# A change to a kernel

A Trainium2 kernel in raw Bass. Each change is traced through the code before it is run; then its result is given, and at the end why.

## The inputs

From the reference program:

~~~python
D_MODEL = 1024
BATCH = 1
SEQ = 256
DEPTH = 2
GRID_W = 64
CTX_LEN = 256
N_MIXERS = 2
N_ATT_LAYERS = (DEPTH + 1) // 2
N_MLSTM_LAYERS = DEPTH // 2
ATT_HEADS = 8
ATT_KV_HEADS = 2
ATT_GROUP = ATT_HEADS // ATT_KV_HEADS
ATT_HEAD_DIM = D_MODEL // ATT_HEADS
ROPE_PAIRS_PER_AXIS = ATT_HEAD_DIM // 4
ROPE_THETA = 10000.0
Q_BLOCK = 128
MLSTM_HEADS = 4
MLSTM_V_DIM = D_MODEL // MLSTM_HEADS
MLSTM_QK_DIM = MLSTM_V_DIM // 2
MLSTM_CONV_W = 3
MLSTM_CHUNK = 64
D_FF = 2816
N_MOD = 9
DEEPNORM_ALPHA = (2.0 * DEPTH) ** 0.25
DEEPNORM_BETA = (8.0 * DEPTH) ** -0.25
LN_EPS = 1e-5
RMS_EPS = 1e-6
DEPTH_2 = 1
N_HEADS = 8
HEAD_DIM = 64
V_DIM = 2 * HEAD_DIM
QK_WIDTH = N_HEADS * 2 * HEAD_DIM
ATTN_WIDTH = N_HEADS * V_DIM
SUBLN_EPS = 1e-5
LRU_WIDTH = D_MODEL
LRU_BLOCKS = 16
LRU_BLOCK_W = LRU_WIDTH // LRU_BLOCKS
CONV_WIDTH = 4
LRU_C = 8.0
N_GROUPS = 4
EXPERTS_PER_GROUP = 8
N_EXPERTS = N_GROUPS * EXPERTS_PER_GROUP
TOP_K_INNER = 2
EXPERT_FF = 512
ROUTER_BIAS_SCALE = 0.01
def setup_inputs(seed=0):
    out = dict(first_inputs(seed))
    for name, value in second_inputs(seed + 1).items():
        if name != "x":
            out[name + "_2"] = value
    return out
def setup_inputs(seed=0):
    import zlib
    import numpy as np
    out = dict(_drawn_inputs(seed))
    spreads = {}
    factors = {'att_q_gain': 8.0,
     'att_k_gain': 8.0,
     'ml_conv_b': 8.0,
     'ml_norm_g': 8.0,
     'lam_q1_2': 8.0,
     'b_rg_2': 26.897,
     'b_ig_2': 5.445,
     'b_rt_group_2': 15.097,
     'b_rt_expert_2': 9.683,
     'g_ple_2': 6.895}
    for name, (base, spread) in spreads.items():
        noise = np.random.default_rng([zlib.crc32(name.encode()), seed]).standard_normal(out[name].shape)
        drawn = base * np.exp(spread * noise) if base else spread * noise
        out[name] = __import__('jax').numpy.asarray(drawn.astype(out[name].dtype))
    for name, factor in factors.items():
        out[name] = (out[name] * factor).astype(out[name].dtype)
    return out
~~~

## The kernel

This version passes the check below. Parts that the changes do not touch are left out, as marked.

~~~python
from contextlib import ExitStack
import numpy as np
import concourse.bass as bass
from concourse import mybir
P = 128
D = 1024
KD = D // P
SEQ = 256
CTX = 256
TOK = SEQ + CTX
FF = 2816
FFB = FF // P
HALF_A, HALF_B = 12, 10
# ... lines 14 to 21 stand in the diff
ALPHA = (2.0 * 2) ** 0.25
LN_EPS, RMS_EPS, SUBLN_EPS = 1e-5, 1e-6, 1e-5
# ... lines 24 to 26 left out
LAM_INIT = 0.8 - 0.6
LRU_C = 8.0
# ... lines 29 to 36 stand in the diff
FIRST = {}
_n = 0
for _name, _count in PLAN:
    FIRST[_name] = (_n, _n + _count)
# ... lines 41 to 48 left out
VEC_AT = {}
_n = 0
for _name, _count in VECTORS:
    VEC_AT[_name] = _n
# ... lines 53 to 71 left out
class Signal:
    def __init__(self, sem):
        self.sem, self.n = sem, 0
# ... lines 75 to 81 stand in the diff
            return ctx.enter_context(nc.sbuf_tensor(name, shape, dt))
        def sig(name):
            return Signal(ctx.enter_context(nc.semaphore(name)))
        raw = sb("raw", [P, RING, TILE])
        whi = sb("whi", [P, RING, TILE], F32R)
        wlo = sb("wlo", [P, RING, TILE], F32R)
# ... lines 88 to 90 left out
        work = sb("work", [P, 12, TOK])
        tmp = sb("tmp", [P, 4, TOK])
        vec = sb("vec", [P, N_VEC - START_VEC])
        const = sb("const", [P, KEPT_CONST])
        mods = sb("mods", [P, 2, 2, N_MOD, KD])
        ones_one = sb("ones_one", [P, SEQ])
        ratio = sb("ratio", [P, SEQ])
# ... lines 98 to 103 stand in the diff
        def ps(i):
            return bank[i // 2][:, i % 2, :]
# ... lines 106 to 113 left out
        ident = cst("ident", 128)
# ... lines 115 to 118 left out
        lo_done = ctx.enter_context(nc.semaphore("lo_done"))
        tile_used = ctx.enter_context(nc.semaphore("tile_used"))
# ... lines 121 to 164 left out
        def split_next(act, n, slot, turn):
            if isinstance(n, int) and n + RING >= TILES:
                act.wait_ge(tile_used, n + 1)
                return
            split_hi(act, n + RING, slot, turn + 1)
        def plain_splits(act, t0, t1):
            each_tile(act, t0, t1, lambda n, slot, turn, _: split_next(act, n, slot, turn))
        def mm3(pe, out, w_hi, w_lo, x_hi, x_lo, start):
            pe.matmul(out, w_hi, x_hi, start=start, stop=False, skip_group_check=True)
            pe.matmul(out, w_hi, x_lo, start=False, stop=False, skip_group_check=True)
            return pe.matmul(out, w_lo, x_hi, start=False, stop=True, skip_group_check=True)
        def c_unit(pe, n, slot, outs, cols=slice(0, TOK), ready=None, start=True, shared=False):
            tile_ready(pe, n, shared)
            for b in range(2):
                for k in range(KD):
                    if ready is not None and b == 0:
                        ready(k)
                    at = slice(k * 256 + b * P, k * 256 + b * P + P)
                    last = mm3(pe, outs[b], whi[:, slot, at], wlo[:, slot, at],
                               xm[:, 0, k, cols], xm[:, 1, k, cols], start and k == 0)
            last.then_inc(tile_used, 1)
        def t_unit(pe, n, slot, outs, blocks, fresh):
            pe.wait_ge(lo_done, n + 1)
            for t in range(blocks):
                at = slice(t * P, t * P + P)
                for k in range(KD):
                    w = slice(k * 256, k * 256 + 256)
                    start = k == 0 and t % 2 == 0 if fresh else k == 0
                    last = mm3(pe, outs[t], xm[:, 0, k, at], xm[:, 1, k, at],
                               whi[:, slot, w], wlo[:, slot, w], start)
            last.then_inc(tile_used, 1)
        def d_unit(pe, n, slot, outs, xs, first, signal=None, shared=False):
            tile_ready(pe, n, shared)
            def one(kk, ko):
                at = slice(kk * D + ko * P, kk * D + ko * P + P)
                x_hi, x_lo = xs(kk)
                width = x_hi.shape[-1]
# ... lines 202 to 213 left out
            last.then_inc(tile_used, 1)
        def d_outs(width):
# ... lines 216 to 221 stand in the diff
        mean_done, cent, squared, var_step, std_done = (sig("mean_done"), sig("cent"), sig("squared"),
                                                        sig("var_step"), sig("std_done"))
        rstd_done, normed = sig("rstd_done"), sig("normed")
        vlink, slink, tlink = sig("vlink"), sig("slink"), sig("tlink")
        def linked(eng, link):
            def run(ins):
                ins.then_inc(link.sem, 1)
                link.n += 1
                eng.wait_ge(link.sem, link.n)
            return run
        class Modulated:
# ... lines 233 to 236 left out
            def act(self, act):
                for k in range(KD):
                    if k >= 2:
                        act.wait_ge(xm_r.sem, self.r + k - 1)
                    for s in range(self.s):
                        at = slice(s * SEQ, s * SEQ + SEQ)
                        nc.scalar.activation(tmp[:, k % 2, at], h[:, k, at], ACT.Identity,
                                             bias=mod(self.layer, self.part, s, k),
                                             scale=mod(self.layer, self.part + 1, s, k)).then_inc(xm_f.sem, 1)
            def dve(self, dve):
                w = slice(0, self.width)
                for k in range(KD):
                    dve.wait_ge(xm_f.sem, self.f + self.s * (k + 1))
                    nc.vector.tensor_copy(xm[:, 0, k, w], tmp[:, k % 2, w]).then_inc(xm_h.sem, 1)
                    dve.wait_ge(xm_h.sem, self.h + k + 1)
                    nc.vector.tensor_tensor(xm[:, 1, k, w], tmp[:, k % 2, w], xm[:, 0, k, w].bitcast(F32),
                                            ALU.subtract).then_inc(xm_r.sem, 1)
# ... lines 254 to 353 left out
        def stage(t0, t1, tensor, vector, scalar):
            with nc.Block(no_gpsimd_drain=True) as block:
                @block.sync
                def _(sp):
                    load_tiles(sp, min(t0 + 2 * RING, TILES), min(t1 + 2 * RING, TILES))
                @block.gpsimd
                def _(pool):
                    split_lo(pool, min(t0 + RING, TILES), min(t1 + RING, TILES))
                @block.scalar
                def _(act):
                    scalar(act)
                @block.vector
                def _(dve):
                    vector(dve)
                @block.tensor
                def _(pe):
                    tensor(pe)
        params_in, silu_c_done, ada_used, row_done = sig("params_in"), sig("silu_c_done"), sig("ada_used"), sig("row_done")
        rows_out, rows_in, turned, masks_done = sig("rows_out"), sig("rows_in"), sig("turned"), sig("masks_done")
        start_vec = tmp[:, 3, 0:START_VEC]
        rows = work[:, :, :].rearrange("p a b -> p (a b)").rearrange("p (g n) -> p g n", g=2)
        with nc.Block(no_gpsimd_drain=True) as block:
            @block.sync
            def _(sp):
                for slot in range(RING):
                    sp.dma_start(raw[:, slot, :], stream[slot]).then_inc(landed[slot], 16)
                with sp.Fori(1, ADA_TILES // RING) as i:
                    for slot in range(RING):
                        sp.wait_ge(ada_used.sem, (i - 1) * RING + slot + 1)
                        sp.dma_start(raw[:, slot, :], stream[i * RING + slot]).then_inc(landed[slot], 16)
                for slot in range(RING):
                    sp.wait_ge(ada_used.sem, ADA_TILES - RING + slot + 1)
                    sp.dma_start(raw[:, slot, :], stream[ADA_TILES + slot]).then_inc(landed[slot], 16)
                for slot in range(RING):
                    sp.wait_ge(lo_done, slot + 1)
                    sp.dma_start(raw[:, slot, :], stream[ADA_TILES + RING + slot]).then_inc(landed[slot], 16)
# ... lines 390 to 394 left out
            def _(act):
                act.dma_start(start_vec, vec_d[:, 0:START_VEC]).then_inc(params_in.sem, 16)
                act.wait_ge(params_in.sem, 16)
                nc.scalar.activation(silu_c[:, :, :].rearrange("p k s -> p (k s)"), start_vec[:, 0:16], ACT.Silu)\
                    .then_inc(silu_c_done.sem, 1)
                act.dma_start(vec[:, :], vec_d[:, START_VEC:N_VEC]).then_inc(params_in.sem, 16)
                act.dma_start(const[:, :], const_d[:, 0:KEPT_CONST]).then_inc(params_in.sem, 16)
                act.dma_start(h[:, :, :], x_d).then_inc(params_in.sem, 16)
                for g in range(ADA_TILES // ADA_GROUP):
# ... lines 404 to 411 stand in the diff
                    nc.scalar.copy(whi[:, n, :], raw[:, n, :]).then_inc(hi_done, 1)
            @block.vector
            def _(dve):
# ... lines 415 to 439 stand in the diff
                def ada(g, slot):
# ... lines 441 to 450 left out
                with pe.Fori(1, ADA_TILES // RING) as i:
                    for slot in range(RING):
                        turn16 = i * 16 + 16
# ... lines 454 to 462 stand in the diff
            mx = Modulated(layer, part, width)
            w = slice(0, width)
            parts = []
# ... lines 466 to 474 left out
            def tensor(pe):
                for i, (g0, g1, d1, ag, hf, hh, hr, rs) in enumerate(parts):
# ... lines 477 to 481 left out
                    if i == 1:
                        pe.wait_ge(res.sem, parts[0][-1].r + KD * parts[0][-1].s)
# ... lines 484 to 488 left out
                    for d in range(g1, d1):
                        pe.wait_ge(hid_r.sem, hr + (g1 - g0))
# ... lines 491 to 507 left out
            def vector(dve):
                mx.dve(dve)
                dve.wait_ge(xm_a.sem, mx.a + KD)
                for i, (g0, g1, d1, ag, hf, hh, hr, rs) in enumerate(parts):
                    if i == 1:
                        dve.wait_ge(tile_used, parts[0][2])
                    def up(n, slot, turn, u, ag=ag, hf=hf, hh=hh, hr=hr):
# ... lines 515 to 518 left out
                        at = slice(u, u + 1) if isinstance(u, int) else bass.ds(u, 1)
# ... lines 520 to 522 left out
                        nc.vector.tensor_tensor(hid[:, 1, at, w], work[:, 3 + slot:4 + slot, w],
                                                hid[:, 0, at, w].bitcast(F32), ALU.subtract).then_inc(hid_r.sem, 1)
                    each_tile(dve, g0, g1, up)
                    if i == 1:
                        dve.wait_ge(res.sem, parts[0][-1].r + KD * parts[0][-1].s)
# ... lines 528 to 535 left out
        v_of = [hid[:, a, 10:12, :].rearrange("p a b -> p (a b)").rearrange("p (t c) -> p t c", t=4) for a in range(2)]
# ... lines 537 to 539 left out
        head_std, head_r = sig("head_std"), sig("head_r")
        def attention_in():
            t0, t1 = FIRST["att_in"]
# ... lines 543 to 559 stand in the diff
                        if j >= 1:
                            pe.wait_ge(head_std.sem, b_std + j)
# ... lines 562 to 567 stand in the diff
                        pe.wait_ge(rope_in.sem, 16)
# ... lines 569 to 574 left out
            def scalar(act):
# ... lines 576 to 587 stand in the diff
                        nc.scalar.activation(work[:, 2:4, :], pair(2)[:, :, :], ACT.Sqrt, bias=eps[:, 1:2], scale=1.0 / P)\
                            .then_inc(head_std.sem, 1)
            def vector(dve):
# ... lines 591 to 593 left out
                for u in range(5):
                    gain = v("q_gain") if u < 4 else v("k_gain")
                    dst = [q_of[a][:, 2 * u:2 * u + 2, :] if u < 4 else k_of[a] for a in range(2)]
# ... lines 597 to 609 left out
                    for b in range(2):
                        run(nc.vector.tensor_tensor(work[:, 4 + b, 0:SEQ], work[:, 7, b * 256:b * 256 + 256],
                                                    work[:, 6, b * 256:b * 256 + 256], ALU.add))
# ... lines 613 to 619 stand in the diff
            stage(t0, t1, tensor, vector, scalar)
        row_max, exp_done, prob_done, prob_t, prob_s, pv_done, o_done = (
            sig("row_max"), sig("exp_done"), sig("prob_done"), sig("prob_t"), sig("prob_s"), sig("pv_done"), sig("o_done"))
        score_done = sig("score_done")
        def attention_core():
            items = [(hd, s) for hd in range(8) for s in range(2)]
            n_items = len(items)
# ... lines 627 to 633 stand in the diff
                hd, s = items[i]
# ... lines 635 to 638 left out
                for q in range(2):
                    at = slice(s * SEQ + q * P, s * SEQ + q * P + P)
# ... lines 641 to 643 left out
            def tensor(pe):
                scores(pe, 0)
# ... lines 646 to 651 stand in the diff
                        if i >= 1:
                            pe.wait_ge(prob_s.sem, b_ps + i)
                        for b in range(k0, k1):
                            for q in range(2):
                                at = (b - k0) * 256 + q * P
# ... lines 657 to 673 stand in the diff
                return [xm[:, a, 6:8, :].rearrange("p a b -> p (a b)") for a in range(2)]
            def scalar(act):
                for i, (hd, s) in enumerate(items):
# ... lines 677 to 680 left out
                    for q in range(2):
                        nc.scalar.activation(work[:, 2 * (i % 2) + q, kk], ps(2 * (i % 2) + q)[:, kk], ACT.Exp,
# ... lines 683 to 688 stand in the diff
                    s = items[i][1]
# ... lines 690 to 696 left out
                for i, (hd, s) in enumerate(items):
# ... lines 698 to 706 left out
                        .then_inc(prob_done.sem, 1)
# ... lines 708 to 735 stand in the diff
                           d == t0, d_block if d == t1 - 1 else None)
                ln.pe(pe)
            def scalar(act):
                plain_splits(act, t0, t1)
# ... lines 740 to 749 stand in the diff
        flat_hid = [hid[:, a, :, :].rearrange("p a b -> p (a b)") for a in range(2)]
        mk = [flat_hid[a][:, 0:4 * TOK].rearrange("p (h t) -> p h t", h=4) for a in range(2)]
        mv = [flat_hid[a][:, 4 * TOK:12 * TOK].rearrange("p (t c) -> p t c", t=4) for a in range(2)]
        q_raw = work[:, 0:2, :].rearrange("p a b -> p (a b)").rearrange("p (h t) -> p h t", h=4)
        o_gate = work[:, 2:6, :].rearrange("p a b -> p (a b)").rearrange("p (k t) -> p k t", k=KD)
# ... lines 755 to 758 left out
        def mlstm_in():
# ... lines 760 to 805 left out
            def vector(dve):
# ... lines 807 to 830 left out
                for j in range(4):
# ... lines 832 to 853 left out
                    if j < 2:
                        dve.wait_ge(conv_act.sem, j + 1)
                        dst = [mk[a][:, 2 * j:2 * j + 2, :] for a in range(2)]
                        run(nc.vector.tensor_copy(dst[0], work[:, 8:10, :]))
                        run(nc.vector.tensor_tensor(dst[1], work[:, 8:10, :], dst[0].bitcast(F32), ALU.subtract))
                for j in range(4):
                    u = 5 + j
                    dve.wait_ge(tile_used, t0 + u + 1)
                    vv = pair(u % 4)[:, :, :].rearrange("p a (t c) -> p (a t) c", c=256)
                    dst = [mv[a][:, :, j * 256:j * 256 + 256] for a in range(2)]
                    run(nc.vector.tensor_copy(dst[0], vv))
                    nc.vector.tensor_tensor(dst[1], vv, dst[0].bitcast(F32), ALU.subtract).then_inc(ml_evac.sem, 1)
            stage(t0, t1, tensor, vector, scalar)
        cols_turned, spread, ml_args, ml_exp, ml_prob, ml_turned, ml_split, ml_num, ml_var, ml_std, ml_hn, ml_hnt, ml_out = (
            sig(n) for n in ("cols_turned", "spread", "ml_args", "ml_exp", "ml_prob", "ml_turned", "ml_split", "ml_num",
# ... lines 869 to 878 stand in the diff
            gcol = tmp[:, 3, 0:256]
            def row(hd, back):
                return hd + 32 * back
            def tensor(pe):
# ... lines 883 to 887 left out
                def front(i):
                    hd, t = items[i]
# ... lines 890 to 898 left out
                    at = slice(t * P, t * P + P)
                    mm3(pe, ps(i % 2), mq[0][:, hd, at], mq[1][:, hd, at], mk[0][:, hd, :], mk[1][:, hd, :], True)\
                        .then_inc(score_done.sem, 1)
                def middle(i):
                    pe.wait_ge(ml_prob.sem, i + 1)
                    if i >= 1:
                        pe.wait_ge(ml_split.sem, i)
# ... lines 906 to 919 stand in the diff
                    pe.wait_ge(ml_hn.sem, i + 1)
                    if i >= 1:
                        pe.wait_ge(ml_out.sem, i)
                    for b in range(2):
                        last = pe.transpose(ps(7)[:, b * P:b * P + P], tmp[:, 0, b * P:b * P + P], ident)
                    last.then_inc(ml_hnt.sem, 1)
                front(0)
# ... lines 927 to 932 stand in the diff
                back_end(n_items - 1)
            def scalar(act):
                act.dma_start(tmp[0:GATE_ROWS, 1:3, :].rearrange("p a b -> p (a b)"),
                              const_d[0:GATE_ROWS, CONST_AT["select"]:CONST_AT["slots"]]).then_inc(select_in.sem, 16)
                act.wait_ge(cols_ready.sem, 1)
                for i in range(n_items + 1):
                    if i < n_items:
                        hd, t = items[i]
# ... lines 941 to 945 left out
                    if i >= 1:
# ... lines 947 to 952 stand in the diff
                run(nc.vector.tensor_tensor(mq[1], q_raw, mq[0].bitcast(F32), ALU.subtract))
# ... lines 954 to 957 left out
                def args(i):
                    hd, t = items[i]
                    dve.wait_ge(spread.sem, hd + 1)
# ... lines 961 to 967 left out
                def probs(i):
                    hd, t = items[i]
# ... lines 970 to 983 left out
                    nc.vector.scalar_tensor_tensor(out=work[:, 8, :], in0=work[:, 8, :], scalar=small[:, 4:5],
                                                   in1=work[:, 9, :], op0=ALU.mult, op1=ALU.add).then_inc(ml_prob.sem, 1)
                def split(i):
                    dve.wait_ge(ml_turned.sem, i + 1)
                    if i >= 1:
                        dve.wait_ge(ml_num.sem, i)
# ... lines 990 to 996 stand in the diff
                    dve.wait_ge(ml_std.sem, i + 1)
# ... lines 998 to 1000 left out
                    nc.vector.tensor_scalar(tmp[:, 0, 0:256], num, small[:, 18:19], small[:, 21:22], ALU.subtract, ALU.mult)\
                        .then_inc(ml_hn.sem, 1)
                def gated(i):
                    hd, t = items[i]
# ... lines 1005 to 1012 left out
                    last.then_inc(ml_out.sem, 1)
                args(0)
                for i in range(n_items):
                    probs(i)
                    if i + 1 < n_items:
                        args(i + 1)
                    split(i)
                    if i >= 1:
# ... lines 1021 to 1027 stand in the diff
        r8 = work[:, 4:8, :].rearrange("p a b -> p (a b)").rearrange("p (k t) -> p k t", k=KD)
        i8 = work[:, 8:12, :].rearrange("p a b -> p (a b)").rearrange("p (k t) -> p k t", k=KD)
        t8 = tmp[:, :, :].rearrange("p a b -> p (a b)").rearrange("p (k t) -> p k t", k=KD)
# ... lines 1031 to 1037 left out
        def lru_in():
            t0, t1 = FIRST["lru_in"]
            rms = RmsNorm("g_mix")
            def tensor(pe):
# ... lines 1042 to 1050 left out
                pe.wait_ge(lo_done, n + 1)
                for kb in range(KD):
# ... lines 1053 to 1055 left out
                    for g in range(2):
                        at = slice((2 * kb + g) * P, (2 * kb + g) * P + P)
# ... lines 1058 to 1271 left out
                def output(i):
                    dve.wait_ge(s["df_std"], i + 1)
                    run(nc.vector.reciprocal(ratio[:, :], sq_buf[:, :]))
                    nc.vector.scalar_tensor_tensor(out=h[:, i, spare], in0=ps(5)[:, 0:256], scalar=sub_gain,
                                                   in1=ratio[:, :], op0=ALU.mult, op1=ALU.mult).then_inc(s["df_out"], 1)
# ... lines 1277 to 1351 left out
        before = work[:, 11, 0:P]
# ... lines 1353 to 1765 left out
        def ple():
# ... lines 1767 to 1779 left out
            def scalar(act):
# ... lines 1781 to 1783 left out
                for u in range(4):
                    n = t0 + 1 + u
                    split_next(act, n, n % RING, (n + ADA_TILES) // RING)
                    act.wait_ge(tile_used, n + 1)
                    nc.scalar.activation(g8[:, 2 * u:2 * u + 2, :],
                                         ps(u).rearrange("p (a b) -> p a b", a=2), ACT.Sigmoid).then_inc(ple_gate.sem, 1)
            def vector(dve):
# ... lines 1791 to 1796 left out
                for k in range(KD):
# ... lines 1798 to 1800 left out
                    nc.vector.tensor_tensor(h[:, k, lat], h[:, k, lat], g8[:, k, :], ALU.add).then_inc(res.sem, 1)
            stage(t0, t1, tensor, vector, scalar)
        def last_norm():
            rms = RmsNorm("g_final")
            def scalar(act):
                rms.act(act)
                act.wait_ge(out_ready.sem, 1)
                act.dma_start(out_d, work[:, 0:KD, lat]).then_inc(out_sent.sem, 16)
# ... lines 1809 to 1812 left out
            stage(TILES, TILES, rms.pe, vector, scalar)
# ... lines 1814 to 1825 stand in the diff
        diff_attention()
# ... lines 1827 to 1835 left out
def pack_stream(a):
    out = np.zeros((ADA_TILES + TILES, P, TILE), np.float32)
    n = 0
    def add(tile):
# ... lines 1840 to 1842 left out
    def columns(w, first=0, count=None):
        for c in range(first, first + (count or w.shape[1] // 256)):
            add(column_tile(w, slice(c * 256, c * 256 + 256)))
# ... lines 1846 to 1848 left out
    def gate_up(w_gate, w_up, j):
        at = slice(j * P, j * P + P)
        add(column_tile(np.concatenate([w_gate[:, at], w_up[:, at]], axis=1), slice(0, 256)))
    def ffn(w_in, w_out):
        for first, count in ((0, HALF_A), (HALF_A, HALF_B)):
            for j in range(first, first + count):
# ... lines 1855 to 1864 stand in the diff
    w = a["ml_w_in"][0]
    gates = np.zeros((D, 256), np.float32)
    gates[:, 0:4], gates[:, 32:36] = w[:, 3072:3076], w[:, 3080:3084]
    gates[:, 128:132], gates[:, 160:164] = w[:, 3076:3080], w[:, 3084:3088]
    columns(gates)
    columns(w, 2, 2)
# ... lines 1871 to 1876 stand in the diff
    columns(w, 12, 4)
    columns(w, 16, 4)
    block = np.zeros((P, KD, 2, P), np.float32)
    for g, name in enumerate(("w_rg_2", "w_ig_2")):
        for b in range(16):
            at = slice(b % 2 * 64, b % 2 * 64 + 64)
# ... lines 1883 to 1917 left out
    parts = {
        "c": np.stack([a["c"][0], a["c_ctx"]], 1).reshape(KD, P, 2).transpose(1, 0, 2).reshape(P, 16),
        "ada_b": blocks(a["ada_b"]), "ln_g": blocks(a["ln_g"]), "ln_b": blocks(a["ln_b"]),
        "q_gain": blocks(a["att_q_gain"]), "k_gain": blocks(a["att_k_gain"]),
        "ml_conv_w": blocks(a["ml_conv_w"]), "ml_conv_b": blocks(a["ml_conv_b"]), "ml_norm_g": blocks(a["ml_norm_g"]),
        "gate_b": gates(a["ml_gate_b"][0]),
# ... lines 1924 to 1930 left out
def pack_constants():
# ... lines 1932 to 1937 left out
    for hd in range(4):
        select[hd, hd], select[32 + hd, 4 + hd] = 1.0, 1.0
    parts = {
# ... lines 1941 to 1946 left out
def kernel(**inputs):
# ... lines 1948 to 1950 left out
    arrays = {
# ... lines 1952 to 1954 left out
        "x_t": np.ascontiguousarray(np.concatenate([a["x"][0], a["ctx"][0]]).T.reshape(KD, P, TOK).transpose(1, 0, 2)),
        "p_t": np.ascontiguousarray(a["p_2"][0, 0].T.reshape(2, P, SEQ).transpose(1, 0, 2)),
# ... lines 1957 to 1965 stand in the diff
~~~

## The check

Each version is built for the chip and then run in the instruction-level simulator with its race detector on. The run must end, and the outputs must be finite and agree with the reference within bounds. A version can fail by a data race, a semaphore race, a deadlock, NaN or inf, wrong values, a read of memory that it has not written, or a refusal by the build. The simulator fills memory that was never written with NaN and refuses most reads of bytes that still belong to an earlier tile. The race detector takes semaphore waits and drains, with what follows from them, as order. Queue order serves between TensorE's matmuls and transposes, except in the row-tile case below; on another engine it does not order a compute instruction's write after an earlier compute instruction's read, whatever the distance. It also counts as data races, when nothing orders them, two engines on one PSUM bank and 32-partition quadrant, reads included; two matmuls from different row tiles of one tiling mode into one bank and quadrant; and two Pool instructions in which different Q7 cores both read or both write the same 16 partitions, the cores being counted from each operand's start partition. A wait on an engine's compute instruction covers its earlier compute instructions. Most reads of SBUF or PSUM bytes last written under another tensor's name are refused, padding included.

## Change 1, to the kernel above

~~~diff
--- before.py
+++ after.py
@@ -14,8 +14,9 @@
 TILE = 2048
 RING = 3
 N_MOD = 9
-ADA_TILES = 2 * N_MOD * D // 256
 ADA_GROUP = 12
+ADA_TILES = 2 * ADA_GROUP
+LATE_GROUPS = 4
 EXPERTS, GROUPS, PER_GROUP, EFF = 32, 4, 8, 512
 FEW = 128
 FFN_TILES = FFB + FFB // 2
@@ -29,8 +30,8 @@
 MASKED = -1e30
 GELU_C = (2.0 / np.pi) ** 0.5
 PLAN = [
-    ("ffn00", FFN_TILES), ("att_in", 6), ("att_out", 4), ("ffn01", FFN_TILES),
-    ("ffn10", FFN_TILES), ("ml_in", 13), ("ml_out", 4), ("ffn11", FFN_TILES),
+    ("ffn00", FFN_TILES), ("att_in", 6 + ADA_GROUP), ("att_core", 2 * ADA_GROUP), ("att_out", 4), ("ffn01", FFN_TILES),
+    ("ffn10", FFN_TILES), ("ml_in", 13), ("ml_core", ADA_GROUP), ("ml_out", 4), ("ffn11", FFN_TILES),
     ("lru_in", 9), ("qkv", 12), ("gates_ab", 8), ("lru_br", 4), ("attn_br", 4), ("w_out", 4),
     ("router", 1), ("experts", EXPERTS * 6), ("ple", 5),
 ]
@@ -75,7 +76,7 @@
     def take(self, k):
         self.n += k
         return self.n - k
-def program(nc, stream, vec_d, const_d, x_d, p_d, ada_d, out_d):
+def program(nc, stream, vec_d, const_d, x_d, p_d, ada_d, late_d, out_d):
     ctx = ExitStack()
     with ctx:
         def sb(name, shape, dt=F32):
@@ -98,6 +99,7 @@
         sq_buf = sb("sq_buf", [P, SEQ])
         eps = sb("eps", [P, 3])
         silu_c = sb("silu_c", [P, KD, 2])
+        split_c = sb("split_c", [P, KD, 4], F32R)
         small = sb("small", [P, 64])
         idx8 = sb("idx8", [P, 2, 2, 8], U32)
         bank = [ctx.enter_context(nc.psum_tensor(f"bank{i}", [P, 2, 512], F32)) for i in range(4)]
@@ -216,6 +218,64 @@
             if width == TOK:
                 return [ps(ko) for ko in range(KD)]
             return [ps(4 + ko // 2)[:, ko % 2 * SEQ:ko % 2 * SEQ + SEQ] for ko in range(KD)]
+        late_copied, late_in, late_sum, late_added = (
+            sig(n) for n in ("late_copied", "late_in", "late_sum", "late_added"))
+        late_stored = [sig(f"late_stored{b}") for b in range(2)]
+        def late_unit(pe, n, i, out):
+            if i >= 1:
+                pe.wait_ge(late_copied.sem, i)
+            pe.wait_ge(lo_done, n + 1)
+            for k in range(KD):
+                at = slice(k * 256, k * 256 + 256)
+                for w in (whi, wlo):
+                    last = pe.matmul(out[0:4, 0:256], split_c[:, k, :], w[:, n % RING, at],
+                                     start=(k == 0 and w is whi), stop=(k == KD - 1 and w is wlo))
+            last.then_inc(tile_used, 1)
+        def late_rows(act, n, i, out, buffers):
+            act.wait_ge(tile_used, n + 1)
+            if i >= 2:
+                act.wait_ge(late_stored[i % 2].sem, 16 * (i // 2))
+            b = slice(i % 2 * 256, i % 2 * 256 + 256)
+            nc.scalar.copy(buffers[0:4, b], out[0:4, 0:256]).then_inc(late_copied.sem, 1)
+            split_next(act, n, n % RING, (n + ADA_TILES) // RING)
+            act.wait_ge(late_copied.sem, i + 1)
+            j = i % ADA_GROUP
+            act.dma_start(late_d[i // ADA_GROUP, :, j * 256:j * 256 + 256], buffers[0:4, b])\
+                .then_inc(late_stored[i % 2].sem, 16)
+        def late_back(act, g0, g1, dst):
+            for b in range(2):
+                act.wait_ge(late_stored[b].sem, 16 * ADA_GROUP * g1 // 2)
+            act.dma_start(dst.rearrange("p (g c) -> p g c", c=P),
+                          late_d[g0:g1].rearrange("g r (l p) -> (r l) g p", p=P)).then_inc(late_in.sem, 16)
+        def late_turn(pe, groups, src):
+            pe.wait_ge(late_in.sem, late_in.take(16) + 16)
+            for g in range(groups):
+                for half in range(2):
+                    last = pe.matmul(ps(7)[:, g * 48:g * 48 + 48], src[:, g * P:g * P + P],
+                                     ident[0:96, half * 48:half * 48 + 48], start=(half == 0), stop=(half == 1),
+                                     skip_group_check=True)
+            last.then_inc(late_sum.sem, 1)
+        def adjust(run, layer, parts):
+            for s in range(2):
+                for part in parts:
+                    m = mods[:, s, layer, part]
+                    if part % 3 == 1:
+                        run(nc.vector.tensor_scalar(m, m, 1.0, None, ALU.add))
+                    if part in (2, 8):
+                        run(nc.vector.tensor_scalar(m, m, 0.5, None, ALU.mult))
+        def late_add(dve, run, g0, g1):
+            n = late_sum.take(1)
+            dve.wait_ge(late_sum.sem, n + 1)
+            sums = ps(7)[:, 0:48 * (g1 - g0)].rearrange("p (g s l) -> p g s l", s=2, l=24)
+            for s in range(2):
+                m = mods[:, s].rearrange("p l m k -> p (l m k)")[:, 48 + 24 * g0:48 + 24 * g1]\
+                    .rearrange("p (g l) -> p g l", l=24)
+                last = nc.vector.tensor_tensor(m, m, sums[:, :, s, :], ALU.add)
+                if s == 0:
+                    run(last)
+            last.then_inc(late_added.sem, 1)
+            dve.wait_ge(late_added.sem, n + 1)
+            return n + 1
         xm_f, xm_h, xm_r, xm_a = sig("xm_f"), sig("xm_h"), sig("xm_r"), sig("xm_a")
         act_gate, hid_f, hid_h, hid_r = sig("act_gate"), sig("hid_f"), sig("hid_h"), sig("hid_r")
         d_block, res = sig("d_block"), sig("res")
@@ -404,8 +464,8 @@
                     act.wait_ge(row_done.sem, ADA_GROUP * (g + 1))
                     act.dma_start(ada_d[:, g * 3072:(g + 1) * 3072], rows[0:2, g % 2, :]).then_inc(rows_out.sem, 16)
                     act.wait_ge(rows_out.sem, 16 * (g + 1))
-                act.dma_start(tmp[0:96, 0, 0:384].rearrange("r (q p) -> r q p", q=3),
-                              ada_d.rearrange("s (l p) -> (s l) p", p=P).rearrange("(q r) p -> r q p", r=96))\
+                act.dma_start(tmp[0:96, 0, 0:P],
+                              ada_d.rearrange("s (l p) -> (s l) p", p=P))\
                     .then_inc(rows_in.sem, 16)
                 for n in range(RING):
                     act.wait_ge(landed[n], 16 * (ADA_TILES // RING) + 16)
@@ -415,25 +475,25 @@
                 nc.vector.memset(eps[:, 0:1], LN_EPS)
                 nc.vector.memset(eps[:, 1:2], RMS_EPS)
                 nc.vector.memset(eps[:, 2:3], 1.0)
+                run = linked(dve, vlink)
+                dve.wait_ge(silu_c_done.sem, 1)
+                run(nc.vector.tensor_copy(split_c[:, :, 0:2], silu_c[:, :, :]))
+                run(nc.vector.tensor_tensor(split_c[:, :, 2:4], silu_c[:, :, :], split_c[:, :, 0:2].bitcast(F32),
+                                            ALU.subtract))
+                for s in range(2):
+                    run(nc.vector.tensor_copy(mods[:, s].rearrange("p l m k -> p (l m k)"),
+                                              start_vec[:, VEC_AT["ada_b"]:VEC_AT["ada_b"] + 144]))
                 for g in range(ADA_TILES // ADA_GROUP):
-                    if g >= 2:
-                        dve.wait_ge(rows_out.sem, 16 * (g - 1))
                     with dve.Fori(0, ADA_GROUP // RING) as i:
                         for slot in range(RING):
                             dve.wait_ge(ada_used.sem, i * RING + (g * ADA_GROUP + slot + 1))
                             nc.vector.tensor_copy(rows[0:2, g % 2, bass.ds(i * (RING * 256) + slot * 256, 256)],
                                                   ps(slot)[0:2, 0:256]).then_inc(row_done.sem, 1)
                 dve.wait_ge(turned.sem, 1)
-                run = linked(dve, vlink)
-                ada_b = start_vec[:, VEC_AT["ada_b"]:VEC_AT["ada_b"] + 144]
                 for s in range(2):
-                    m = mods[:, s].rearrange("p l m k -> p (l m k)")
-                    run(nc.vector.tensor_tensor(m, ps(3)[:, s * 144:s * 144 + 144], ada_b, ALU.add))
-                    for layer in range(2):
-                        for part in (1, 4, 7):
-                            run(nc.vector.tensor_scalar(mods[:, s, layer, part], mods[:, s, layer, part], 1.0, None, ALU.add))
-                        for part in (2, 8):
-                            run(nc.vector.tensor_scalar(mods[:, s, layer, part], mods[:, s, layer, part], 0.5, None, ALU.mult))
+                    m = mods[:, s, 0].rearrange("p m k -> p (m k)")[:, 0:48]
+                    run(nc.vector.tensor_tensor(m, m, ps(3)[:, s * 48:s * 48 + 48], ALU.add))
+                adjust(run, 0, range(6))
             @block.tensor
             def _(pe):
                 pe.wait_ge(silu_c_done.sem, 1)
@@ -454,9 +514,7 @@
                         ada(i * RING + slot, slot)
                 pe.wait_ge(rows_in.sem, 16)
                 pe.wait_ge(params_in.sem, 64)
-                for q in range(3):
-                    last = pe.transpose(ps(3)[:, q * 96:q * 96 + 96], tmp[0:96, 0, q * P:q * P + P], ident[0:96, 0:96])
-                last.then_inc(turned.sem, 1)
+                pe.transpose(ps(3)[:, 0:96], tmp[0:96, 0, 0:P], ident[0:96, 0:96]).then_inc(turned.sem, 1)
         def ffn(name, layer, which, width):
             t0, _ = FIRST[name]
             part = 6 * which
@@ -543,17 +601,22 @@
             mx = Modulated(0, 3, TOK)
             b_sq, b_rms, b_f, b_sw, b_r = sq_done.take(5), rms_done.take(5), head_f.take(5), swapped.take(5), head_r.take(6)
             b_std = head_std.take(5)
+            late_bank, buffers = ps(7), tmp[:, 3, :]
+            def late(unit, u, b, *more):
+                if u < 6:
+                    unit(t0 + 3 * u + 1 + b, 2 * u + b, late_bank, *more)
             def tensor(pe):
                 for u in range(8):
                     if u < 5:
                         if u >= 2:
                             pe.wait_ge(head_f.sem, b_f + u - 1)
-                        c_unit(pe, t0 + u, (t0 + u) % RING, [ps(2 * (u % 2)), ps(2 * (u % 2) + 1)],
+                        c_unit(pe, t0 + 3 * u, t0 % RING, [ps(2 * (u % 2)), ps(2 * (u % 2) + 1)],
                                ready=mx.ready(pe) if u == 0 else None)
                     if u == 5:
                         pe.wait_ge(head_f.sem, b_f + 4)
-                        t_unit(pe, t0 + 5, (t0 + 5) % RING,
+                        t_unit(pe, t0 + 15, t0 % RING,
                                [ps(2 + t // 2)[:, t % 2 * 256:t % 2 * 256 + 256] for t in range(4)], 4, False)
+                    late(lambda *at: late_unit(pe, *at), u, 0)
                     if 1 <= u <= 5:
                         j = u - 1
                         pe.wait_ge(sq_done.sem, b_sq + j + 1)
@@ -562,6 +625,7 @@
                         for b in range(2):
                             last = pe.matmul(ps(4 + b), ones_one[:, 0:P], work[:, b, :], start=True, stop=True)
                         last.then_inc(rms_done.sem, 1)
+                    late(lambda *at: late_unit(pe, *at), u, 1)
                     if 2 <= u <= 6:
                         j = u - 2
                         pe.wait_ge(head_f.sem, b_f + j + 1)
@@ -576,12 +640,15 @@
                 act.dma_start(rope, const_d[:, KEPT_CONST:KEPT_CONST + 2 * SEQ + 128]).then_inc(rope_in.sem, 16)
                 mx.act(act)
                 for u in range(6):
-                    split_next(act, t0 + u, (t0 + u) % RING, (t0 + u + ADA_TILES) // RING)
+                    split_next(act, t0 + 3 * u, t0 % RING, (t0 + 3 * u + ADA_TILES) // RING)
                     if u < 5:
-                        act.wait_ge(tile_used, t0 + u + 1)
+                        act.wait_ge(tile_used, t0 + 3 * u + 1)
                         if u >= 1:
                             act.wait_ge(rms_done.sem, b_rms + u)
                         nc.scalar.activation(work[:, 0:2, :], pair(u % 2)[:, :, :], ACT.Square).then_inc(sq_done.sem, 1)
+                    for b in range(2):
+                        late(lambda *at: late_rows(act, *at), u, b, buffers)
+                    if u < 5:
                         act.wait_ge(rms_done.sem, b_rms + u + 1)
                         if u >= 1:
                             act.wait_ge(head_f.sem, b_f + u)
@@ -613,7 +680,7 @@
                     run(nc.vector.tensor_copy(dst[0], work[:, 4:6, :]))
                     nc.vector.tensor_tensor(dst[1], work[:, 4:6, :], dst[0].bitcast(F32), ALU.subtract)\
                         .then_inc(head_r.sem, 1)
-                dve.wait_ge(tile_used, t1)
+                dve.wait_ge(tile_used, t0 + 16)
                 vv = pair(1)[:, :, :].rearrange("p a (t c) -> p (a t) c", c=256)
                 run(nc.vector.tensor_copy(v_of[0], vv))
                 nc.vector.tensor_tensor(v_of[1], vv, v_of[0].bitcast(F32), ALU.subtract).then_inc(head_r.sem, 1)
@@ -627,7 +694,12 @@
             b_sc, b_mx, b_ex, b_pr, b_pt, b_ps, b_pv, b_o = (
                 score_done.take(n_items), row_max.take(n_items), exp_done.take(2 * n_items), prob_done.take(n_items),
                 prob_t.take(n_items), prob_s.take(n_items), pv_done.take(n_items), o_done.take(n_items))
-            t0 = FIRST["att_in"][1]
+            t0, t1 = FIRST["att_core"]
+            late_bank, buffers = ps(7), tmp[:, 0, :]
+            def late(unit, i, b, *more):
+                if i < n_items and not (b == 1 and i % 2):
+                    j = i + (i + 1) // 2 + b
+                    unit(t0 + j, ADA_GROUP + j, late_bank, *more)
             def keys(s):
                 return (0, 4) if s == 0 else (2, 4)
             def scores(pe, i):
@@ -646,6 +718,7 @@
                 for i in range(n_items + 1):
                     if i + 1 < n_items:
                         scores(pe, i + 1)
+                    late(lambda *at: late_unit(pe, *at), i, 0)
                     if i < n_items:
                         k0, k1 = keys(items[i][1])
                         pe.wait_ge(prob_done.sem, b_pr + i + 1)
@@ -657,17 +730,18 @@
                                 last = pe.transpose(ps(4 + at // 512)[:, at % 512:at % 512 + P],
                                                     work[:, 2 * (i % 2) + q, b * P:b * P + P], ident)
                         last.then_inc(prob_t.sem, 1)
+                    late(lambda *at: late_unit(pe, *at), i, 1)
                     if i >= 1:
                         j = i - 1
                         hd, s = items[j]
                         k0, k1 = keys(s)
                         pe.wait_ge(prob_s.sem, b_ps + j + 1)
-                        if j >= 2:
-                            pe.wait_ge(o_done.sem, b_o + j - 1)
+                        if j >= 1:
+                            pe.wait_ge(o_done.sem, b_o + j)
                         c0 = hd // 4 * P
                         for b in range(k0, k1):
                             pt = slice((b - k0) * 256, (b - k0) * 256 + 256)
-                            last = mm3(pe, ps(6 + j % 2)[:, 0:256], v_of[0][:, b, c0:c0 + P], v_of[1][:, b, c0:c0 + P],
+                            last = mm3(pe, ps(6)[:, 0:256], v_of[0][:, b, c0:c0 + P], v_of[1][:, b, c0:c0 + P],
                                        pt_of(j)[0][:, pt], pt_of(j)[1][:, pt], b == k0)
                         last.then_inc(pv_done.sem, 1)
             def pt_of(j):
@@ -683,6 +757,9 @@
                                              bias=small[:, 4 + 2 * (i % 2) + q:5 + 2 * (i % 2) + q], scale=ATT_SCALE,
                                              accum_out=small[:, 8 + 2 * (i % 2) + q:9 + 2 * (i % 2) + q])\
                             .then_inc(exp_done.sem, 1)
+                    for b in range(2):
+                        late(lambda *at: late_rows(act, *at), i, b, buffers)
+                late_back(act, 0, 3, tmp[0:96, 1, 0:384])
             def vector(dve):
                 run = linked(dve, vlink)
                 def maxima(i):
@@ -708,28 +785,30 @@
                     dve.wait_ge(prob_t.sem, b_pt + i + 1)
                     if i >= 1:
                         dve.wait_ge(pv_done.sem, b_pv + i)
+                        output(dve, i - 1, run)
                     n = (k1 - k0) * 256
                     src = pair(2)[:, :, :].rearrange("p a b -> p (a b)")[:, 0:n]
                     run(nc.vector.tensor_copy(pt_of(i)[0][:, 0:n], src))
                     nc.vector.tensor_tensor(pt_of(i)[1][:, 0:n], src, pt_of(i)[0][:, 0:n].bitcast(F32), ALU.subtract)\
                         .then_inc(prob_s.sem, 1)
-                    if i >= 1:
-                        output(dve, i - 1, run)
                 output(dve, n_items - 1, run)
             def output(dve, j, run):
                 hd, s = items[j]
                 dve.wait_ge(pv_done.sem, b_pv + j + 1)
-                nc.vector.tensor_copy(work[:, 4 + hd, s * SEQ:s * SEQ + SEQ], ps(6 + j % 2)[:, 0:256])\
+                nc.vector.tensor_copy(work[:, 4 + hd, s * SEQ:s * SEQ + SEQ], ps(6)[:, 0:256])\
                     .then_inc(o_done.sem, 1)
-            stage(t0, t0, tensor, vector, scalar)
-        def project(name, layer, part, width, index, source):
+            stage(t0, t1, tensor, vector, scalar)
+        def project(name, layer, part, width, index, source, late, late_src):
             t0, t1 = FIRST[name]
+            late_parts = [((g + 2) // 3, range((g + 2) % 3 * 3, (g + 2) % 3 * 3 + 3)) for g in range(*late)]
             rs = Residual(t1, layer, part, width)
             ln = LayerNorm(index, width, rs)
             b_r = xm_r.take(KD)
             w = slice(0, width)
             outs = d_outs(width)
             def tensor(pe):
+                late_turn(pe, late[1] - late[0], late_src)
+                pe.wait_ge(late_added.sem, late_sum.n)
                 for d in range(t0, t1):
                     pe.wait_ge(xm_r.sem, b_r + 2 * (d - t0) + 2)
                     d_unit(pe, d, d % RING, outs, lambda kk, j=d - t0: (xm[:, 0, 2 * j + kk, w], xm[:, 1, 2 * j + kk, w]),
@@ -740,10 +819,13 @@
                 ln.act(act)
             def vector(dve):
                 run = linked(dve, vlink)
+                late_add(dve, run, *late)
                 for k in range(KD):
                     run(nc.vector.tensor_copy(xm[:, 0, k, w], source(k)))
                     nc.vector.tensor_tensor(xm[:, 1, k, w], source(k), xm[:, 0, k, w].bitcast(F32), ALU.subtract)\
                         .then_inc(xm_r.sem, 1)
+                for layer, parts in late_parts:
+                    adjust(run, layer, parts)
                 rs.dve(dve)
                 ln.dve(dve)
             stage(t0, t1, tensor, vector, scalar)
@@ -869,10 +951,15 @@
                              "ml_var", "ml_std", "ml_hn", "ml_hnt", "ml_out"))
         cols_ready, select_in = sig("cols_ready"), sig("select_in")
         def mlstm_core():
-            t0 = FIRST["ml_in"][1]
+            t0, t1 = FIRST["ml_core"]
             items = [(hd, t) for hd in range(4) for t in range(2)]
             n_items = len(items)
             b_sc = score_done.take(n_items)
+            late_bank, buffers = ps(6), work[:, 0, :]
+            def late(unit, i, b, *more):
+                if i < n_items and not (b == 1 and i % 2):
+                    j = i + (i + 1) // 2 + b
+                    unit(t0 + j, 3 * ADA_GROUP + j, late_bank, *more)
             rows = slice(0, GATE_ROWS)
             mpt = [xm[:, a, 2, :] for a in range(2)]
             select = tmp[0:GATE_ROWS, 1:3, :].rearrange("p a b -> p (a b)").rearrange("p (r c) -> p r c", r=8)
@@ -906,14 +993,15 @@
                     for b in range(4):
                         last = pe.transpose(ps(4)[:, b * P:b * P + P], work[:, 8, b * P:b * P + P], ident)
                     last.then_inc(ml_turned.sem, 1)
+                    late(lambda *at: late_unit(pe, *at), i, 1)
+                    if i >= 1:
+                        pe.wait_ge(ml_hn.sem, i)
                     pe.wait_ge(ml_split.sem, i + 1)
-                    if i >= 2:
-                        pe.wait_ge(ml_hn.sem, i - 1)
                     hd = items[i][0]
                     for b in range(4):
                         pt = slice(b * P, b * P + P)
                         vc = slice(hd * 256, hd * 256 + 256)
-                        last = mm3(pe, ps(5 + i % 2)[:, 0:256], mpt[0][:, pt], mpt[1][:, pt],
+                        last = mm3(pe, ps(5)[:, 0:256], mpt[0][:, pt], mpt[1][:, pt],
                                    mv[0][:, b, vc], mv[1][:, b, vc], b == 0)
                     last.then_inc(ml_num.sem, 1)
                 def back_end(i):
@@ -927,6 +1015,7 @@
                 for i in range(n_items):
                     if i + 1 < n_items:
                         front(i + 1)
+                    late(lambda *at: late_unit(pe, *at), i, 0)
                     middle(i)
                     if i >= 1:
                         back_end(i - 1)
@@ -947,6 +1036,9 @@
                         act.wait_ge(ml_var.sem, i)
                         nc.scalar.activation(small[:, 20:21], small[:, 19:20], ACT.Sqrt, bias=eps[:, 0:1])\
                             .then_inc(ml_std.sem, 1)
+                    for b in range(2):
+                        late(lambda *at: late_rows(act, *at), i, b, buffers)
+                late_back(act, 3, 4, work[0:96, 1, 0:P])
             def vector(dve):
                 run = linked(dve, vlink)
                 run(nc.vector.tensor_copy(mq[0], q_raw))
@@ -990,7 +1082,7 @@
                     run(nc.vector.tensor_copy(mpt[0], ps(4)))
                     nc.vector.tensor_tensor(mpt[1], ps(4), mpt[0].bitcast(F32), ALU.subtract).then_inc(ml_split.sem, 1)
                 def norm(i):
-                    num = ps(5 + i % 2)[:, 0:256]
+                    num = ps(5)[:, 0:256]
                     dve.wait_ge(ml_num.sem, i + 1)
                     run(nc.vector.bn_stats(small[:, 8:14], num))
                     nc.vector.bn_aggr(small[:, 18:20], small[:, 8:14]).then_inc(ml_var.sem, 1)
@@ -1021,7 +1113,7 @@
                         gated(i - 1)
                     norm(i)
                 gated(n_items - 1)
-            stage(t0, t0, tensor, vector, scalar)
+            stage(t0, t1, tensor, vector, scalar)
         lat = slice(0, SEQ)
         spare = slice(SEQ, TOK)
         g8 = work[:, 0:4, :].rearrange("p a b -> p (a b)").rearrange("p (k t) -> p k t", k=KD)
@@ -1814,12 +1906,12 @@
         ffn("ffn00", 0, 0, TOK)
         attention_in()
         attention_core()
-        project("att_out", 0, 5, TOK, 1, lambda k: work[:, 4 + k, :])
+        project("att_out", 0, 5, TOK, 1, lambda k: work[:, 4 + k, :], (0, 3), tmp[0:96, 1, 0:384])
         ffn("ffn01", 0, 1, TOK)
         ffn("ffn10", 1, 0, TOK)
         mlstm_in()
         mlstm_core()
-        project("ml_out", 1, 5, SEQ, 4, lambda k: o_gate[:, k, :])
+        project("ml_out", 1, 5, SEQ, 4, lambda k: o_gate[:, k, :], (3, 4), work[0:96, 1, 0:P])
         ffn("ffn11", 1, 1, SEQ)
         lru_in()
         qkv()
@@ -1855,10 +1947,12 @@
                 gate_up(w_in[:, :FF], w_in[:, FF:], j)
             for r in range(first // 2, (first + count) // 2):
                 add(row_tile(w_out, r))
-    for layer in range(2):
-        columns(a["ada_w"][layer])
+    columns(a["ada_w"][0], 0, ADA_TILES)
     ffn(a["ffn_w_in"][0, 0], a["ffn_w_out"][0, 0])
-    columns(a["att_w_in"][0])
+    for u in range(6):
+        columns(a["att_w_in"][0], u, 1)
+        columns(a["ada_w"][0], ADA_TILES + 2 * u, 2)
+    columns(a["ada_w"][1], 0, 2 * ADA_GROUP)
     rows(a["att_w_out"][0])
     ffn(a["ffn_w_in"][0, 1], a["ffn_w_out"][0, 1])
     ffn(a["ffn_w_in"][1, 0], a["ffn_w_out"][1, 0])
@@ -1871,6 +1965,7 @@
     columns(w, 0, 2)
     columns(w, 4, 4)
     columns(w, 8, 4)
+    columns(a["ada_w"][1], 2 * ADA_GROUP, ADA_GROUP)
     rows(a["ml_w_out"][0])
     ffn(a["ffn_w_in"][1, 1], a["ffn_w_out"][1, 1])
     w = a["w_in_2"][0]
@@ -1957,9 +2052,10 @@
     }
     nc = bacc.Bacc("TRN2", target_bir_lowering=False, num_devices=1)
     args = [nc.dram_tensor(name, x.shape, F32, kind="ExternalInput").ap() for name, x in arrays.items()]
-    ada_rows = nc.dram_tensor("ada_rows", (2, 2 * N_MOD * D), F32, kind="Internal").ap()
+    ada_rows = nc.dram_tensor("ada_rows", (2, ADA_TILES * 256), F32, kind="Internal").ap()
+    late_rows = nc.dram_tensor("late_rows", (LATE_GROUPS, 4, ADA_GROUP * 256), F32, kind="Internal").ap()
     out = nc.dram_tensor("out", (P, KD, SEQ), F32, kind="ExternalOutput").ap()
-    program(nc, *args, ada_rows, out)
+    program(nc, *args, ada_rows, late_rows, out)
     r = run_bass_kernel_spmd(nc, [arrays], core_ids=[0])
     y = r.results[0]["out"]
     return np.ascontiguousarray(y.transpose(1, 0, 2).reshape(D, SEQ).T).reshape(1, SEQ, D)
~~~

### Trace

1. Hunks in order.
- Constants: ADA_TILES 72 to 24, LATE_GROUPS 4. PLAN: att_in 18, att_core 24, ml_core 12.
- `split_c` [P, 8, 4] F32R, 128 bytes per partition. Six new semaphores.
- Helpers: late_unit, late_rows, late_back, late_turn, adjust, late_add; they touch tile_used, lo_done and ps(7).
- First block: ada_d reload of 96 rows; split_c and mods set by DVE; one transpose into ps(3).
- attention_in: tile numbers t0 + 3u, late units in ps(7), rows in `tmp[:, 3, :]`.
- attention_core: late in ps(7), rows in tmp 0, PV only in ps(6), `output` moved up, read-back into tmp 1.
- project: late_turn into ps(7), late_add, adjust.
- mlstm_core: late in ps(6), rows in work 0, numerator only in ps(5), read-back into work 1.
- pack_stream and DRAM tensors.

2. Tile numbering. ffn00 is 33 tiles, so att_in is 33..50, att_core 51..74, att_out 75..78, ffn01 79..111, ffn10 112..144, ml_in 145..157, ml_core 158..169. The late tiles are 12 + 24 + 12 = 48, and 24 + 48 = 72, the old total. ADA_TILES is a multiple of 3, so slot `n % RING` agrees with the stream position; 33 % 3 = 0, so `t0 % RING` is right for t0 + 3u. The shift of 36 or 48 keeps later slots the same.
In the stream, att_in alternates one att_w_in tile with ada_w[0] tiles 24+2u and 25+2u; att_core takes ada_w[1] 0..23; ml_core takes 24..35. That is the PE order.

3. First block. DVE waits `silu_c_done` >= 1. ACT increments it after its wait on the start_vec DMA, so both silu_c and the ada_b columns are there. Each split_c and mods write goes through `run`. With two groups, g is 0 and 1, so does the lost `rows_out` wait matter? `rows[0:2, g % 2]` never returns to a half; that closes it. ada_d is 2 x 6144, giving (2·48) x 128 = 96 rows; ps(3) column s·48+l holds block l, matching `[:, 0:48]`, parts 0..5 of layer 0. adjust gives +1 to parts 1 and 4 and halves part 2. mods starts from the bias in all 144 columns.

4. Late arithmetic. Stationary split_c is [128, 4], moving w is [128, 256]: output [4, 256], with both whi and wlo. Rows are hi s0, hi s1, lo s0, lo s1. Each late_d group is 4 x 3072; `(r l) g p` gives row r·24+l. In late_turn, half 0 picks rows 0..47 and half 1 picks rows 48..95, accumulating hi and lo into column g·48+s·24+l. Does the next g's start wipe a prior sum? It clears bits over the bank, not data, as the Trainium skill's PSUM page states; group g-1 has finished accumulating by then. late_add reads `(g s l)`, and mods columns 48+24·g0 onward are layer 0 parts 6..8, then layer 1. late_parts gives g=0: layer 0, 6..8; g=1: layer 1, 0..2; g=2: 3..5; g=3: 6..8. Each is adjusted once, before ffn01, ffn10, mlstm and ffn11 need it.

5. Row buffers. late_rows i=0 waits tile_used n+1, copies, increments late_copied, waits i+1, then issues the DMA. At i=2 it waits late_stored[0] >= 16, the DMA of i=0. At i=13 it waits late_stored[1] >= 96, that is i = 1, 3, .., 11. Only one DMA per parity is outstanding at its wait, so the full count is unambiguous. late_unit i waits late_copied >= i before rewriting the bank. late_back waits 16·12·3//2 = 288 = 18 DMAs per parity, and 384 for the second, all 24. DRAM write to read is therefore ordered.

6. attention_in for deadlock. PE at u=1: c_unit tile 36, late 2 (late_copied 2), then sq_done 1 and rms_done 1, then late 3. ACT at u=0: split 36, Square 0, late_rows 0 and 1 (splitting 37 and 38), then rms_done 1. late_rows 1 needs late_unit 1, on PE at u=0, before any rms wait. So PE has tiles 36 and 37 before ACT blocks.
Middle u=3: PE late 7 needs copy 6 from ACT u=3, which is past the std of u=2; that needs rms_done 3, issued on PE before late 7. At u=5, late 10 needs copy 9, made on ACT u=4 before its rms_done wait. V waits `t0 + 16`, the t_unit's increment. All progress. ps(7) against the swap matmul, and tmp 3 against `rope`: those lines are left out.

7. attention_core. j = i + (i+1)//2 + b: i=0 gives 0, 1; i=1: 2; i=2: 3, 4; i=14: 21, 22; i=15: 23. All 24 are in order on both engines.
Single PV bank: PV j waits o_done j, the copy of j-1. DVE at i waits pv_done i, does output(i-1), then writes pt. PE at i: transposes i, late (i,1), PV i-1 needing prob_s i and o_done i-1, both from DVE i-1. No cycle. ACT's late_rows(i,1) needs transposes i, which need exp i, earlier on ACT. Scores use banks 0 to 3, transposes 4 and 5, PV 6, late 7.

8. project. d_outs(TOK) includes ps(7). Could the d_units overwrite it before late_add reads it? `pe.wait_ge(late_added.sem, late_sum.n)`: the value depends on vector being traced first. stage defines the vector body before tensor, so n is 1, then 2, provided the block traces bodies in that order. late_in waits are 16, then 32. Residual and LayerNorm work waits on PE signals that follow late_turn, so tmp 1 is consumed first. late_add's second add carries late_added, and DVE waits on it before adjust.

9. mlstm_core. work 0 is q_raw. Who orders the first copy into it after DVE's reads? front(0) consumes mq[0] and mq[1], and PE must have them before late_unit 0; its tile_used precedes ACT's copy. That wait itself is in left-out lines. j runs 0, 1, 2, 3, 4, 5, .., 11.
ps(5): `pe.wait_ge(ml_hn.sem, i)` puts the numerator of i after norm(i-1). norm(i-1) needs ml_std i, from ACT iteration i before its late_rows; that sqrt needs ml_var i, from numerator i-1, issued on PE at i-1. No cycle at i=1, 4 or 7. At i=8 ACT only does the sqrt, since late is guarded, then late_back into work 1. Other unseen uses of ps(6) cannot be checked.

10. Legality. PSUM is touched by PE, ACT and DVE only; late_add has one PSUM input; late_unit stays in one bank. Growth is 128 bytes per partition.

11. Weighing. No printed line gives a fault. The riskiest new access is the d_unit write of ps(7) after late_add reads it, closed by `pe.wait_ge(late_added.sem, late_sum.n)`. Next are unseen uses of ps(7), tmp 3 and ps(6). The forecast is a pass.

Verdict before the run: it passes the check (chance of passing: 80 in 100).

### Result

The version passed the check.

## Why change 1 passed

A near version failed with a semaphore race:

~~~text
SemaphoreRace: Activation (I-2476) waits for semaphore $108 late_stored >= 16, which can be met by Activation (I-2458) (incremented it to 16) and also by Activation (I-2465) (incremented it to 32): on hardware the wait may pass after either.
~~~

From that version to this one:

~~~diff
--- before.py
+++ after.py
@@ -219,6 +219,7 @@
                 return [ps(ko) for ko in range(KD)]
             return [ps(4 + ko // 2)[:, ko % 2 * SEQ:ko % 2 * SEQ + SEQ] for ko in range(KD)]
-        late_copied, late_stored, late_in, late_sum, late_added = (
-            sig(n) for n in ("late_copied", "late_stored", "late_in", "late_sum", "late_added"))
+        late_copied, late_in, late_sum, late_added = (
+            sig(n) for n in ("late_copied", "late_in", "late_sum", "late_added"))
+        late_stored = [sig(f"late_stored{b}") for b in range(2)]
         def late_unit(pe, n, i, out):
             if i >= 1:
@@ -234,5 +235,5 @@
             act.wait_ge(tile_used, n + 1)
             if i >= 2:
-                act.wait_ge(late_stored.sem, 16 * (i - 1))
+                act.wait_ge(late_stored[i % 2].sem, 16 * (i // 2))
             b = slice(i % 2 * 256, i % 2 * 256 + 256)
             nc.scalar.copy(buffers[0:4, b], out[0:4, 0:256]).then_inc(late_copied.sem, 1)
@@ -240,7 +241,9 @@
             act.wait_ge(late_copied.sem, i + 1)
             j = i % ADA_GROUP
-            act.dma_start(late_d[i // ADA_GROUP, :, j * 256:j * 256 + 256], buffers[0:4, b]).then_inc(late_stored.sem, 16)
+            act.dma_start(late_d[i // ADA_GROUP, :, j * 256:j * 256 + 256], buffers[0:4, b])\
+                .then_inc(late_stored[i % 2].sem, 16)
         def late_back(act, g0, g1, dst):
-            act.wait_ge(late_stored.sem, 16 * ADA_GROUP * g1)
+            for b in range(2):
+                act.wait_ge(late_stored[b].sem, 16 * ADA_GROUP * g1 // 2)
             act.dma_start(dst.rearrange("p (g c) -> p g c", c=P),
                           late_d[g0:g1].rearrange("g r (l p) -> (r l) g p", p=P)).then_inc(late_in.sem, 16)
~~~

The place most likely to break is the two-halved row buffer. `late_rows` sends each row from `buffers[0:4, b]` by DMA and rewrites that half two trips later, so it must know that one particular DMA has landed.

This version counts each half separately: `act.wait_ge(late_stored[i % 2].sem, 16 * (i // 2))`. At i = 2 the even semaphore can reach 16 only through DMA 0, since the next even DMA is issued after the wait. At i = 13 the odd one must show 96, which is all six odd DMAs issued so far. `late_back` waits for 288 on each, that is 18 DMAs per half, and later for 384, that is 24.

The near version used one `late_stored` and `16 * (i - 1)`. At i = 2 it waited for 16 while DMAs 0 and 1 could both be in flight. The message names two increments, to 16 and to 32, and says the wait "may pass after either"; these are likely those two DMAs.

The deciding rule stands in both the message and the Trainium skill's DMA page: DMAs in flight that share a semaphore can fill each other's count, and completion is not FIFO per issuing engine. A passed wait then does not prove DMA 0 finished reading its half. The near version on a chip: not run.

The trace in hindsight. The forecast was right. Step 5 decided it: it counted each parity alone and saw "Only one DMA per parity is outstanding at its wait", which is exactly what the near version lacked.

Steps 6 and 9 rested on left-out lines, as they said: `rope` and the swap matmul against tmp 3 and `ps(7)`, other uses of `ps(6)`, and PE's wait before `work[:, 0, :]` is reused. Step 8 rested on the block tracing its vector body before its tensor body. The pass settles these doubts for the simulator only.

To carry over. When a change sends rows by DMA from alternating buffer halves, check that at every wait on a DMA semaphore only the DMAs whose completion is being required can have raised it, or that any other increment is ordered after theirs; one semaphore per in-flight half gives that.
